# A change to a kernel

A Trainium2 kernel in raw Bass. Each change is traced through the code before it is run; then its result is given, and at the end why.

## The inputs

From the reference program:

~~~python
D_MODEL = 1024
BATCH = 1
SEQ = 256
DEPTH = 2
A_HEAD_DIM = 64
A_HEADS = D_MODEL // A_HEAD_DIM
DILATED_PAIRS = ((128, 1), (512, 4), (2048, 16))
DBLK = 128
MLA_HEADS = D_MODEL // 64
Q_RANK = 3 * D_MODEL // 8
KV_RANK = D_MODEL // 4
NOPE_DIM = 64
ROPE_DIM = 32
QK_DIM = NOPE_DIM + ROPE_DIM
V_DIM = 64
QBLK = 128
ROPE_THETA = 10000.0
N_EXPERTS = 64
N_GROUPS = 8
TOPK_GROUPS = 4
TOP_K = 6
EXPERT_DIM = D_MODEL // 4
SHARED_DIM = D_MODEL // 4
ROUTED_SCALE = 2.5
EXPERT_BLOCK = 256
NORM_EPS = 1e-6
kernel_name = 'yoco_dilated_mla_moe_adaln_block'
_drawn_inputs = setup_inputs
def setup_inputs(seed: int = 0) -> dict:
    key = jax.random.key(seed)
    ks = jax.random.split(key, 40)
    ctr = [0]
    def nxt():
        ctr[0] += 1
        return ks[ctr[0] - 1]
    f32 = jnp.float32
    D = D_MODEL
    n_a, n_b = _layer_split()
    def w(shape, fan_in, scale=1.0):
        return jax.random.normal(nxt(), shape, f32) * (scale * fan_in ** -0.5)
    def gain(shape):
        return 1.0 + 0.05 * jax.random.normal(nxt(), shape, f32)
    def small(shape, s):
        return s * jax.random.normal(nxt(), shape, f32)
    x = jax.random.normal(nxt(), (BATCH, SEQ, D), f32)
    c = jax.random.normal(nxt(), (BATCH, D), f32)
    pos = (jnp.arange(SEQ, dtype=jnp.int32)[None, :]
           + jax.random.randint(nxt(), (BATCH, 1), 0, 64, dtype=jnp.int32))
    return {
        'x': x, 'c': c, 'pos': pos,
        'ada_w': w((DEPTH, D, 6 * D), D, 0.5),
        'ada_b': small((DEPTH, 6 * D), 0.05),
        'norm1_g': gain((DEPTH, D)),
        'norm2_g': gain((DEPTH, D)),
        'a_w_qkv': w((n_a, D, 3 * A_HEADS * A_HEAD_DIM), D),
        'a_q_norm': gain((n_a, A_HEAD_DIM)),
        'a_k_norm': gain((n_a, A_HEAD_DIM)),
        'a_w_o': w((n_a, A_HEADS * A_HEAD_DIM, D), A_HEADS * A_HEAD_DIM),
        'kv_ada_w': w((D, 2 * D), D, 0.5),
        'kv_ada_b': small((2 * D,), 0.05),
        'kv_norm_g': gain((D,)),
        'kv_w_down': w((D, KV_RANK + ROPE_DIM), D),
        'kv_latent_norm': gain((KV_RANK,)),
        'kv_w_uk': w((KV_RANK, MLA_HEADS * NOPE_DIM), KV_RANK),
        'kv_w_uv': w((KV_RANK, MLA_HEADS * V_DIM), KV_RANK),
        'kv_k_norm': gain((QK_DIM,)),
        'b_w_dq': w((n_b, D, Q_RANK), D),
        'b_q_latent_norm': gain((n_b, Q_RANK)),
        'b_w_uq': w((n_b, Q_RANK, MLA_HEADS * QK_DIM), Q_RANK),
        'b_q_norm': gain((n_b, QK_DIM)),
        'b_w_o': w((n_b, MLA_HEADS * V_DIM, D), MLA_HEADS * V_DIM),
        'moe_w_router': w((DEPTH, D, N_EXPERTS), D),
        'moe_router_bias': small((DEPTH, N_EXPERTS), 0.01),
        'moe_w_gate_up': w((DEPTH, N_EXPERTS, D, 2 * EXPERT_DIM), D),
        'moe_w_down': w((DEPTH, N_EXPERTS, EXPERT_DIM, D), EXPERT_DIM),
        'moe_shared_gate_up': w((DEPTH, D, 2 * SHARED_DIM), D),
        'moe_shared_down': w((DEPTH, SHARED_DIM, D), SHARED_DIM),
    }
def setup_inputs(seed=0):
    import zlib
    import numpy as np
    out = dict(_drawn_inputs(seed))
    spreads = {}
    factors = {'kv_norm_g': 4.284,
     'kv_latent_norm': 3.358,
     'kv_k_norm': 5.584,
     'b_q_latent_norm': 4.97,
     'b_q_norm': 7.57}
    for name, (base, spread) in spreads.items():
        noise = np.random.default_rng([zlib.crc32(name.encode()), seed]).standard_normal(out[name].shape)
        drawn = base * np.exp(spread * noise) if base else spread * noise
        out[name] = __import__('jax').numpy.asarray(drawn.astype(out[name].dtype))
    for name, factor in factors.items():
        out[name] = (out[name] * factor).astype(out[name].dtype)
    return out
~~~

## The kernel

This version passes the check below. Parts that the changes do not touch are left out, as marked.

~~~python
import itertools
from contextlib import ExitStack
import numpy as np
import concourse.bass as bass
from concourse import mybir
P = 128
F32 = mybir.dt.float32
F32R = mybir.dt.float32r
I32 = mybir.dt.int32
ALU = mybir.AluOpType
ACT = mybir.ActivationFunctionType
AX_X = mybir.AxisListType.X
N = 256
NT = N // P
D = 1024
KT = D // P
H = 16
HD = 64
QR = 384
KVR = 256
ROPE = 32
QK = HD + ROPE
QW = 4 * QK
# ... lines 24 to 32 left out
ADA = 4 * 512
# ... lines 34 to 43 left out
PASSES, PARTS, RANK_OF = [], [], []
# ... lines 45 to 47 left out
    for rank, width in parts:
# ... lines 49 to 54 left out
        for s0 in range(0, width, tile):
# ... lines 56 to 76 left out
NP = len(PASSES)
# ... lines 78 to 84 left out
EARLY_UNITS = ((("gu", 0, 0), 8), (("gu", 1, 0), 9), (("gu", 0, 1), 0), (("gu", 1, 1), 1), (("gu", 2, 0), 2), (("gu", 3, 0), 3),
               (("dn", 0, 0), 10), (("dn", 1, 0), 11))
# ... lines 87 to 89 left out
ROUTER_UNIT = 17
# ... lines 91 to 117 left out
        for item in loads[-1]:
# ... lines 119 to 124 left out
UNIT, USERS, LOADS = assign_units()
# ... lines 126 to 167 left out
def build(nc: bass.Bass, t: dict, out: bass.AP):
    with ExitStack() as ctx:
        sems = {}
        def sem(name):
            if name not in sems:
                sems[name] = ctx.enter_context(nc.semaphore(name))
            return sems[name]
        def sb(name, shape, dt=F32, scope=ctx):
            return scope.enter_context(nc.sbuf_tensor(name, shape, dt))
        bank = [ctx.enter_context(nc.psum_tensor(f"bank{i}", [P, 512], F32)) for i in range(8)]
        x = sb("x", [P, NT, D])
        xn = sb("xn", [P, NT, D])
        hT = sb("hT", [P, KT, N])
# ... lines 181 to 195 left out
        csilu = sb("csilu", [P, KT])
# ... lines 197 to 200 left out
        small = sb("small", [P, 64])
# ... lines 202 to 219 left out
            ada_row = sb("ada_row", [P, 512], scope=att)
# ... lines 221 to 233 left out
                acc = sb("acc", [P, ADA], scope=heads)
            with ExitStack() as second:
                q_sb = sb("q_sb", [P, NT, H, QK], scope=second)
                k_sb = sb("k_sb", [P, NT, H, QK], scope=second)
                kpe = sb("kpe", [P, NT, ROPE], scope=second)
# ... lines 239 to 253 left out
            def hs_row(r):
                return hs_rs[:, r, :, :].rearrange("p t h -> p (t h)")
# ... lines 256 to 298 left out
        junk = sb("junk", [P, D])
# ... lines 300 to 303 left out
        def rows_loads():
            loads_a, loads_b = [], []
            for name in ("ada_b", "norm1_g", "norm2_g", "kv_ada_b", "kv_norm_g", "b_q_latent_norm", "kv_latent_norm"):
                r0, r1 = VR[name]
                src = t[name]
                if len(src.shape) == 2:
                    src = src.rearrange("l (k p) -> (l k) p", p=P)
                else:
                    src = src.rearrange("(k p) -> k p", p=P)
                tile, off, to = (rows_a, 0, loads_a) if r0 < P else (rows_b, P, loads_b)
                to.append((tile[r0 - off:r1 - off, :], src))
            for name, n, reps in (("a_q_norm", HD, 2), ("a_k_norm", HD, 2), ("b_q_norm", QK, 1), ("kv_k_norm", QK, 1)):
                src = t[name] if len(t[name].shape) == 2 else t[name].rearrange("(a n) -> a n", a=1)
# ... lines 317 to 322 left out
        def chunk(name, src, k, n):
            chunks.append((name, src, k, n))
        def by_rows(w):
            return w.rearrange("(k p) n -> p k n", p=P)
        def ada_chunks(g, k0, k1):
            for k in range(k0, k1):
                src, j = (t["ada_w"][g // 3], g % 3) if g < 6 else (t["kv_ada_w"], 0)
                chunk(("ada", g, k), src.rearrange("(p k) n -> p k n", k=KT)[:, k:k + 1, j * ADA:(j + 1) * ADA], 1, ADA)
# ... lines 331 to 337 stand in the diff
            ada_chunks(g, 0, KT)
        for l in range(2):
# ... lines 340 to 352 stand in the diff
            def wo_chunk(j):
                chunk(("wo", l, j), wo[:, :, j * 256:(j + 1) * 256], KT, 256)
            def sgu_chunk(j):
                chunk(("sgu", l, j), sgu[:, :, j * 256:(j + 1) * 256], KT, 256)
# ... lines 357 to 374 left out
        number = {c[0]: i for i, c in enumerate(chunks)}
        def ring_of(i):
            return (i + 4) % RING
        unit_at, xg = [], []
        for l in range(2):
# ... lines 380 to 382 left out
            unit_at.append(halves + [w_gu_x[:, h, :] for h in range(2)] + [w.rearrange("p f n -> p (f n)") for w in w_dn_0]
                           + [xn[:, :, :].rearrange("p t n -> p (t n)"), ring[:, free[0], :], ring[:, a, :], ring[:, b, :],
                              hT[:, :, :].rearrange("p k n -> p (k n)"),
                              gate_all[:, 0:2, :].rearrange("p a d -> p (a d)")])
            xg.append([ring[:, r, :].rearrange("p (k c) -> p k c", k=KT) for r in free[1:]])
# ... lines 388 to 402 stand in the diff
                eng.wait_ge(sem("shared_done"), l + 1)
            elif kind == "gu":
                eng.wait_ge(sem(f"gu_done{l}"), 2 * PASS_OF[j] + 1 + half)
            else:
                eng.wait_ge(sem(f"down_done{l}"), 2 * PASS_OF[j] + 2)
# ... lines 408 to 411 left out
        def freed(eng, name):
            i = number[name]
            eng.wait_ge(sem(f"chunk_used{ring_of(i)}"), i // RING + 1)
# ... lines 415 to 431 left out
        def link(eng, ins):
            s = sem("chain_" + eng[0])
            eng[1] += 1
            ins.then_inc(s, 1)
            eng[2].wait_ge(s, eng[1])
        block = ctx.enter_context(nc.Block())
        @block.sync
        def _(sp):
            def load_chunks(names):
                for name in names:
                    i = number[name]
                    _, src, k, n = chunks[i]
                    if i >= RING:
                        sp.wait_ge(sem(f"chunk_used{ring_of(i)}"), i // RING)
                    sp.dma_start(slot(name), src).then_inc(sem(f"chunk_in{ring_of(i)}"), 16)
# ... lines 447 to 457 left out
            def unit_load(l, item, e=None):
# ... lines 459 to 461 left out
                if before >= 0:
                    wait_read(sp, l, USERS[u][before])
# ... lines 464 to 471 left out
                if item == SHARED:
                    dst, src = down_of(l, item), by_rows(t["moe_shared_down"][l])
                elif kind == "gu":
                    dst, src = gu_half(l, j, half), gu_src[l](e)[:, half * KT // 2:(half + 1) * KT // 2, :]
                else:
                    dst, src = down_of(l, item), dn_src[l](e)
                sp.dma_start(dst, src).then_inc(sem(f"unit_in{u}"), 16)
            def last_down(l, item, e, f):
                u = UNIT[item]
                if f == 0:
                    wait_read(sp, l, USERS[u][USERS[u].index(item) - 1])
                sp.dma_start(down_of(l, item)[:, f:f + 1, :], dn_src[l](e)[:, f:f + 1, :])\
                  .then_inc(sem(f"unit_in{u}" if f == 0 else "last_in"), 16)
            def fixed_loads(l, items):
                for item, _ in items:
                    unit_load(l, item, item[1])
            gu_all = t["moe_w_gate_up"].rearrange("l e (p k) n -> l p e k n", p=P)
            dn_all = t["moe_w_down"].rearrange("l e (p k) n -> l p e k n", p=P)
# ... lines 490 to 496 stand in the diff
                    sp.dma_start(x[:, :, :], t["x"].rearrange("b (t p) d -> p (b t) d", p=P)).then_inc(sem("x_in"), 16)
                    for j in range(4):
                        by_p = t["ada_w"][0].rearrange("(p k) n -> p k n", k=KT)
# ... lines 500 to 505 left out
                    for dst, src in ROWS_B:
                        sp.dma_start(dst, src).then_inc(sem("rows_b_in"), 16)
# ... lines 508 to 541 left out
                    sp.dma_start(ropeg[:, 0, :], t["b_q_norm"][0:1, HD:QK].broadcast_to([P, ROPE])).then_inc(sem("router_in"), 16)
# ... lines 543 to 546 left out
                    fixed_loads(0, EARLY_UNITS[6:8])
                    load_chunks([("sgu", 0, 1)])
                    done = cut[0]
# ... lines 550 to 563 stand in the diff
                    done = cut[l]
                sp.wait_ge(sem("x_part"), 8 * l + 4)
                sp.wait_ge(sem("ada_sums"), SUMS_TURN[ADA_IN_WO[l]])
                fixed_loads(l, LATE_UNITS)
                fixed_loads(l, LAST_UNITS)
                sp.wait_ge(sem("order"), l + 1)
                for items in LOADS:
                    index = {j: sp.value_load(tab_i[0:1, j:j + 1], min_val=0, max_val=E - 1)
                             for j in sorted({j for _, j, _ in items if j != "shared"})}
                    for item in items:
                        if items is LOADS[-1] and item[0] == "dn":
                            last_down(l, item, index[item[1]], 0)
                        else:
                            unit_load(l, item, index.get(item[1]))
                    if items is LOADS[-1]:
# ... lines 579 to 588 stand in the diff
                trips = sp.value_load(tab_i[0:1, ITEMS:ITEMS + 1], min_val=NP, max_val=NP + OVER // 2)
                with sp.If(trips > NP):
                    with sp.Fori(NP, trips) as p:
                        sp.wait_ge(sem(f"gu_done{l}"), 2 * p)
                        sp.wait_ge(sem(f"down_done{l}"), 2 * p)
                        for u in range(2):
                            e = sp.value_load(tab_i[0:1, bass.ds(2 * p + (E + u - 2 * NP), 1)], min_val=0, max_val=E - 1)
                            sp.dma_start(w_gu_0[u][:, :, :], gu_src[l](e)).then_inc(sem(f"over_in{l}"), 16)
# ... lines 597 to 607 stand in the diff
                sp.wait_ge(sem("x_part"), 13 + half)
                sp.wait_ge(sem("x_act"), 1 + half)
# ... lines 610 to 612 left out
        def _(pe):
            def use(name):
                i = number[name]
                pe.wait_ge(sem(f"chunk_in{ring_of(i)}"), 16 * (i // RING + 1))
                return slot(name)
            def used(name, ins):
                ins.then_inc(sem(f"chunk_used{ring_of(number[name])}"), 1)
            def mm(o, a, b, first, last):
                return nc.tensor.matmul(o, a, b, start=first, stop=last)
            def tr(o, a, rows=P):
                return nc.tensor.transpose(o, a, const("ident")[0:rows, 0:rows])
            def fill(n, w=None, b=5):
# ... lines 625 to 632 stand in the diff
                    for kk in range(2):
                        for ti in range(NT):
                            k = 2 * j + kk
                            last = tr(bank[j][:, kk * N + ti * P:kk * N + (ti + 1) * P], xn[:, ti, k * P:(k + 1) * P])
                    last.then_inc(sem("xT_ps"), 1)
                if n == 3:
# ... lines 639 to 649 stand in the diff
            def ada_sums(g):
# ... lines 651 to 662 stand in the diff
            def ada_steps(g, k0, k1):
                if k0 == 0:
                    pe.wait_ge(sem("mod_sb"), ADA_TURN[g])
# ... lines 666 to 672 left out
            def gate_half(n, half, b=7):
                g = GATE_GROUP[n]
                q = 2 * (n % 2) + half
                pe.wait_ge(sem("mod_sb"), ADA_TURN[g] + 1)
# ... lines 677 to 680 left out
            def attention(l, q_of, k_of):
                heads, pairs = H * l, H // 2 * l
                def scores(g):
                    if g >= 2:
                        pe.wait_ge(sem("s_ready"), heads + 2 * g - 2)
# ... lines 686 to 689 left out
                def p_transposes(h):
                    pe.wait_ge(sem("p_norm"), heads + h + 1)
                    if h >= 2:
                        pe.wait_ge(sem("pT_sb"), heads + h - 1)
# ... lines 694 to 905 left out
                pe.wait_ge(sem("order"), l + 1)
# ... lines 907 to 985 left out
                    pe.wait_ge(sem("hT_dve"), 1)
# ... lines 987 to 1002 left out
                pe.wait_ge(sem("row_sb"), j + 1)
# ... lines 1004 to 1007 left out
                pe.wait_ge(sem("hT_dve"), j + 1)
# ... lines 1009 to 1025 left out
            pe.wait_ge(sem("csilu"), 1)
# ... lines 1027 to 1076 left out
            pair = lambda tt: (lambda h: tt[HD * (h % 2):HD * (h % 2) + HD, h // 2, :])
            attention(0, pair(qT), pair(kT))
# ... lines 1079 to 1114 stand in the diff
            pe.wait_ge(sem("lat_n"), 2)
            for kk in range(3):
                for ti in range(NT):
# ... lines 1118 to 1136 stand in the diff
                    if g >= 2:
                        pe.wait_ge(sem("mT_act" if side == 0 else "mT_dve"), g - 1)
                    for hh_ in range(2):
                        for ti in range(NT):
                            last = tr(bank[b + g % 2][0:QK, hh_ * N + ti * P:hh_ * N + (ti + 1) * P],
# ... lines 1142 to 1155 stand in the diff
        @block.scalar
        def _(act):
            A = ["act", 0, act]
            def after(name):
                freed(act, name)
            def copy(o, i, **kw):
                return nc.scalar.activation(o, i, ACT.Copy, **kw)
# ... lines 1163 to 1165 left out
            for dst, src in ROWS_A:
                act.dma_start(dst, src).then_inc(sem("rows_in"), 16)
            act.wait_ge(sem("c_in"), 16)
            nc.scalar.activation(csilu[:, :], c_col[:, :], ACT.Silu).then_inc(sem("csilu"), 1)
            def norm_root(n):
                if n == 0:
                    act.wait_ge(sem("x_in"), 16)
                    act.wait_ge(sem("const_in"), 16)
                    for ti in range(NT):
                        link(A, nc.scalar.activation(hT[:, 0:D // N, :].rearrange("p k n -> p (k n)"), x[:, ti, :], ACT.Square,
                                                     accum_out=small[:, ti:ti + 1]))
                elif n == 2:
                    for half in range(2):
                        for ti in range(NT):
                            act.wait_ge(sem("x_part"), 4 * n - 3 + 2 * half + ti)
                            nc.scalar.activation(squares[:, 2 * ti + half, :], x[:, ti, half * 512:(half + 1) * 512], ACT.Square,
                                                 accum_out=part_sums[:, ti, half:half + 1]).then_inc(sem("sq_part"), 1)
                else:
                    for c in range(4):
                        act.wait_ge(sem("x_part"), 4 * n - 3 + c)
                        for ti in range(NT):
                            last = nc.scalar.activation(squares[:, c, ti * N:(ti + 1) * N], x[:, ti, c * N:(c + 1) * N], ACT.Square,
                                                        accum_out=part_sums[:, ti, c:c + 1])
# ... lines 1189 to 1196 left out
            def ada_rows(g):
                if g in SUMS_TURN:
                    act.wait_ge(sem("ada_sums"), SUMS_TURN[g])
                if g == 6:
                    after(("ada", g, KT - 1))
                copy(row_of[g][:, :], bank[7][:, :]).then_inc(sem("row_sb"), 1)
# ... lines 1203 to 1214 left out
                        last.then_inc(sem("hT_act"), 1)
# ... lines 1216 to 1306 left out
            for j in range(4):
                act.wait_ge(sem("ada_0_used"), j + 1)
                copy(ada_row[:, :], bank[7][:, :]).then_inc(sem("row_sb"), 1)
            for c in range(12):
# ... lines 1311 to 1316 left out
                if c < 8:
# ... lines 1318 to 1320 left out
                    nc.scalar.activation(sq[:, c % 2, :], bank[QKV_BANK[c % 5]][:, :], ACT.Square).then_inc(sem("sq"), 1)
# ... lines 1322 to 1324 left out
                if c >= 4:
                    b = c - 4
                    act.wait_ge(sem("qkT_ps"), b + 1)
                    src = bank[4 + b % 2][:, :]
# ... lines 1329 to 1331 left out
                    else:
                        copy(kT[:, 2 * b - 8:2 * b - 6, :].rearrange("p k n -> p (k n)"), src).then_inc(sem("qkT_sb"), 1)
            ada_rows(2)
            attention(0)
            norm(1, ((1, 24, hT),))
# ... lines 1337 to 1355 stand in the diff
            for kk in range(3):
# ... lines 1357 to 1380 stand in the diff
            after(("uv", 1, 0))
            for ti in range(NT):
                copy(v_sb[:, ti, 512:1024], bank[4 + 2 * ti + 1][:, :]).then_inc(sem("up_act"), 1)
            for g in range(8):
# ... lines 1385 to 1392 stand in the diff
        @block.vector
        def _(dve):
            V = ["dve", 0, dve]
            v = nc.vector
            def after(name):
                freed(dve, name)
            def flat(a):
                return a.rearrange("p a b -> p (a b)")
            v.memset(gate_all[:, 0, 0:N], 0.0).then_inc(sem("bank_zero"), 1)
            v.memset(bank[7][:, :], 0.0).then_inc(sem("bank_zero"), 1)
            def modulation(g, a=None, s0=None, gain=None):
                bias = col("kv_ada_b", 0, 16) if g == 6 else col("ada_b", 16 * g, 16)
                dve.wait_ge(sem("ada_ps"), ADA_TURN[g] + 1)
                v.tensor_tensor(mod[:, 16 * g:16 * g + 16], bank[7][:, 0:16], bias, ALU.add).then_inc(sem("mod_sb"), 1)
                dve.wait_ge(sem("mod_sb"), ADA_TURN[g] + 1)
# ... lines 1408 to 1415 left out
            def ada_step(g, k):
                i = number[("ada", g, k)]
                if k == 0 and g != 1:
                    dve.wait_ge(sem("ada_sums"), SUMS_TURN[g] - 1)
                dve.wait_ge(sem(f"chunk_in{ring_of(i)}"), 16 * (i // RING + 1))
                w = slot(("ada", g, k))[:, 0, :]
                if k == 0:
                    ins = v.tensor_scalar(acc[:, :], w, csilu[:, 0:1], None, ALU.mult)
                else:
                    ins = v.scalar_tensor_tensor(out=acc[:, :], in0=w, scalar=csilu[:, k:k + 1], in1=acc[:, :], op0=ALU.mult,
# ... lines 1426 to 1442 stand in the diff
                    v.tensor_reduce(small[:, 0:2], part_sums[:, :, 0:2 if n == 2 else 4], AX_X, ALU.add).then_inc(sem("x_ss"), 1)
                dve.wait_ge(sem("x_rt"), n + 1)
                link(V, v.reciprocal(small[:, 4:6], small[:, 2:4]))
# ... lines 1446 to 1455 left out
            def norm(n, outs):
                if n != 2:
                    g = ADA_IN_WO[n // 2]
                    dve.wait_ge(sem("ada_sums"), SUMS_TURN[g])
                    v.tensor_copy(row_of[g][:, :], bank[7][:, :]).then_inc(sem("row_sb"), 1)
# ... lines 1461 to 1473 left out
                        last.then_inc(sem("hT_dve"), 1)
# ... lines 1475 to 1613 left out
                v.tensor_copy(tab_i[:, 0:E], bank[1][0:1, 0:E]).then_inc(sem("order"), 1)
# ... lines 1615 to 1724 left out
                last.then_inc(sem("hT_dve"), 1)
# ... lines 1726 to 1732 left out
            dve.wait_ge(sem("csilu"), 1)
# ... lines 1734 to 1737 left out
            for c in range(12):
# ... lines 1739 to 1760 left out
                if c < 8:
# ... lines 1762 to 1770 left out
                    v.tensor_tensor(qkn[:, c % 4, :].rearrange("p (g d) -> p g d", d=HD),
                                    bank[QKV_BANK[c % 5]][:, :].rearrange("p (g d) -> p g d", d=HD),
                                    srs[:, c, :].unsqueeze(2).broadcast_to([P, 8, HD]), ALU.mult).then_inc(sem("qkv_sb"), 1)
# ... lines 1774 to 1779 left out
            attention(0)
# ... lines 1781 to 1799 stand in the diff
            gain_q = ropeg[:, 0, :].rearrange("p (a r) -> p a r", a=2)
            for n, (f, a) in enumerate(((cos, 0), (sin, 1), (sin, 0), (cos, 1))):
                last = v.tensor_tensor(rope_q[:, n, :, :], f, gain_q[:, a:a + 1, :].broadcast_to([P, NT, half_r]), ALU.mult)
            link(V, last)
            def rotate(a, b, fs, shape):
# ... lines 1805 to 1808 left out
                for n, (m, f) in enumerate(zip((a, b, a, b), fs)):
                    last = v.tensor_tensor(r[n], m, f, ALU.mult)
# ... lines 1811 to 1829 stand in the diff
                dve.wait_ge(sem("qk_rt"), j + 2)
                r = slice(8 * j, 8 * j + 8)
                link(V, v.reciprocal(hs_row(4)[:, r], hs_row(2)[:, r]))
                qj = q_sb[:, :, 4 * j:4 * j + 4, :]
                v.tensor_tensor(qj, qj, hs_row(4)[:, r].rearrange("p (t h) -> p t h", t=NT).unsqueeze(3)
                                .broadcast_to([P, NT, 4, QK]), ALU.mult).then_inc(sem("qk_norm"), 1)
            def k_norm():
                dve.wait_ge(sem("qk_rt"), 1)
                link(V, v.reciprocal(hs_row(5), hs_row(3)))
                for ti in range(NT):
                    for half in range(2):
                        hs = slice(8 * half, 8 * half + 8)
                        v.tensor_tensor(k_sb[:, ti, hs, 0:HD], bank[4 + 2 * ti + half][:, :].rearrange("p (h d) -> p h d", d=HD),
                                        hs_rs[:, 5, ti, hs].unsqueeze(2).broadcast_to([P, 8, HD]), ALU.mult)
                    last = v.tensor_tensor(k_sb[:, ti, :, HD:QK], kpe[:, ti:ti + 1, :].broadcast_to([P, H, ROPE]),
# ... lines 1845 to 1858 stand in the diff
                       [rope_q[:, n, :, :].unsqueeze(2).broadcast_to([P, NT, 4, half_r]) for n in range(4)], [P, NT, 4, half_r])
            q_norm(3)
            after(("uv", 1, 0))
            for ti in range(NT):
                v.tensor_copy(v_sb[:, ti, 0:512], bank[4 + 2 * ti][:, :]).then_inc(sem("up_dve"), 1)
# ... lines 1864 to 1869 stand in the diff
            gate_half(3, 0)
# ... lines 1871 to 1892 left out
~~~

## The check

Each version is built for the chip and then run in the instruction-level simulator with its race detector on. The run must end, and the outputs must be finite and agree with the reference within bounds. A version can fail by a data race, a semaphore race, a deadlock, NaN or inf, wrong values, a read of memory that it has not written, or a refusal by the build. The simulator fills memory that was never written with NaN and refuses most reads of bytes that still belong to an earlier tile. The race detector takes semaphore waits and drains, with what follows from them, as order. Queue order serves between TensorE's matmuls and transposes, except in the row-tile case below; on another engine it does not order a compute instruction's write after an earlier compute instruction's read, whatever the distance. It also counts as data races, when nothing orders them, two engines on one PSUM bank and 32-partition quadrant, reads included; two matmuls from different row tiles of one tiling mode into one bank and quadrant; and two Pool instructions in which different Q7 cores both read or both write the same 16 partitions, the cores being counted from each operand's start partition. A wait on an engine's compute instruction covers its earlier compute instructions. Most reads of SBUF or PSUM bytes last written under another tensor's name are refused, padding included.

## Change 1, to the kernel above

~~~diff
--- before.py
+++ after.py
@@ -331,7 +331,10 @@
         ADA_IN_WO = (3, 5)
         ADA_TURN = {1: 4, 2: 5, 6: 6, 3: 7, 4: 8, 5: 9}
         AMP_TURN = {1: 5, 2: 7, 3: 8}
-        SUMS_TURN = {1: 1, 2: 2, 3: 3, 4: 4, 5: 5}
+        SUMS_TURN = {1: 1, 2: 2, 3: 3, 4: 5, 5: 6}
+        PART_SUMS = 4
+        ROW_TURN = {1: 4, 2: 5, 6: 6, 3: 7, 4: 9, 5: 10}
+        PART_ROW = 8
         GATES_BY = {1: 0, 2: 2, 6: 4, 4: 4, 3: 4, 5: 6}
         GATE_GROUP = (1, 2, 4, 5)
         for g in (1, 2, 6):
@@ -340,13 +343,11 @@
             if l == 1:
                 kvd = by_rows(t["kv_w_down"])
                 dq = by_rows(t["b_w_dq"][0])
-                chunk(("kvd", 1, 0), kvd[:, :, 0:KVR], KT, KVR)
-                chunk(("dq", 1, 0), dq[:, :, 0:256], KT, 256)
-                chunk(("kvd", 1, 1), kvd[:, :, KVR:KVR + ROPE], KT, ROPE)
-                chunk(("dq", 1, 1), dq[:, :, 256:QR], KT, QR - 256)
+                chunk(("dq", 1, 1), dq[:, KT // 2:KT, :], KT // 2, QR)
+                chunk(("dq", 1, 0), dq[:, 0:KT // 2, :], KT // 2, QR)
                 chunk(("uk", 1, 0), by_rows(t["kv_w_uk"]), 2, D)
-                for j in range(4):
-                    chunk(("uq", 1, j), by_rows(t["b_w_uq"][0])[:, :, j * QW:(j + 1) * QW], 3, QW)
+                chunk(("kvd", 1, 1), kvd[:, KT // 2:KT, :], KT // 2, KVR + ROPE)
+                chunk(("kvd", 1, 0), kvd[:, 0:KT // 2, :], KT // 2, KVR + ROPE)
                 chunk(("uv", 1, 0), by_rows(t["kv_w_uv"]), 2, D)
             wo = by_rows(t["a_w_o"][0] if l == 0 else t["b_w_o"][0])
             sgu = by_rows(t["moe_shared_gate_up"][l])
@@ -388,15 +389,20 @@
             if l == 0:
                 xg_rings = free[1:]
                 unit_of_ring = {free[0]: 13, a: 14, b: 15}
-        ADA_4_UNIT = (11, 8, 9, 0, 1, 2, 3, 10)
+        ADA_4_UNIT = (16, 17, 9, 4, 5, 11, 6, 8)
+        ADA_4_PE, ADA_4_ACC = 4, 5
         ada_4 = [unit_at[1][u] for u in ADA_4_UNIT]
+        UQ_UNIT = (0, 1, 2, 10)
+        uq_w = [unit_at[1][u][:, 0:3 * QW].rearrange("p (k n) -> p k n", k=3) for u in UQ_UNIT]
+        def wait_between(eng, u):
+            eng.wait_ge(sem(f"unit_in{u}"), 16 * (len(USERS[u]) + 1))
         def gu_half(l, j, half):
             return unit_at[l][UNIT[("gu", j, half)]].rearrange("p (k n) -> p k n", k=KT // 2)
         def down_of(l, item):
             return unit_at[l][UNIT[item]].rearrange("p (f n) -> p f n", f=FE // P)
         def wait_unit(eng, l, item):
             u = UNIT[item]
-            eng.wait_ge(sem(f"unit_in{u}"), 16 * (l * (len(USERS[u]) + (u in ADA_4_UNIT)) + USERS[u].index(item) + 1))
+            eng.wait_ge(sem(f"unit_in{u}"), 16 * (l * (len(USERS[u]) + (u in ADA_4_UNIT + UQ_UNIT)) + USERS[u].index(item) + 1))
         def wait_read(eng, l, item):
             kind, j, half = item
             if item == SHARED:
@@ -490,7 +496,7 @@
             gu_src = [lambda e, l=l: gu_all[l][:, bass.ds(e, 1), :, :].rearrange("p e k n -> p (e k) n") for l in range(2)]
             dn_src = [lambda e, l=l: dn_all[l][:, bass.ds(e, 1), :, :].rearrange("p e k n -> p (e k) n") for l in range(2)]
             order = [c[0] for c in chunks]
-            cut = [number[("kvd", 1, 0)], len(order)]
+            cut = [number[("dq", 1, 1)], len(order)]
             done = 0
             for l in range(2):
                 if l == 0:
@@ -550,14 +556,20 @@
                 else:
                     sp.wait_ge(sem("x_part"), 8)
                     gate_bias(1, 1)
-                    wait_read(sp, 0, USERS[ROUTER_UNIT][-1])
+                    fixed_loads(1, EARLY_UNITS[5:6])
+                    sp.wait_ge(sem("row_sb"), PART_ROW + 1)
                     router_load(1)
-                    load_chunks(order[done:number[("ada", 5, 0)]])
-                    done = number[("ada", 5, 0)]
-                    sp.wait_ge(sem("ada_4_used"), KT)
-                    fixed_loads(1, EARLY_UNITS[0:7])
+                    fixed_loads(1, EARLY_UNITS[1:2])
+                    load_chunks(order[done:done + 2])
+                    sp.wait_ge(sem("ada_4_used"), KT - ADA_4_PE)
+                    fixed_loads(1, EARLY_UNITS[0:1])
+                    load_chunks(order[done + 2:done + 5])
+                    done += 5
                     sp.wait_ge(sem("qk_ss"), 1)
                     wo_last_load(1)
+                    for j, i in enumerate((2, 3, 4, 6)):
+                        sp.wait_ge(sem("uq_ps"), j + 1)
+                        fixed_loads(1, EARLY_UNITS[i:i + 1])
                     sp.wait_ge(sem("ada_sums"), SUMS_TURN[4])
                     fixed_loads(1, EARLY_UNITS[7:8])
                     load_chunks(order[done:cut[l]])
@@ -579,10 +591,25 @@
                         for item in items:
                             if item[0] == "dn":
                                 last_down(l, item, index[item[1]], 1)
+                def ada_4_load(k):
+                    u = ADA_4_UNIT[k]
+                    wait_read(sp, 0, USERS[u][-1])
+                    sp.dma_start(ada_4[k].rearrange("p (a n) -> p a n", a=1),
+                                 t["ada_w"][1].rearrange("(p k) n -> p k n", k=KT)[:, k:k + 1, ADA:2 * ADA])\
+                      .then_inc(sem(f"unit_in{u}"), 16)
+                def unit_ring_load(name):
+                    wait_read(sp, 0, USERS[unit_of_ring[ring_of(number[name])]][-1])
+                    load_chunks([name])
                 if l == 0:
-                    for name in (("kvd", 1, 0), ("dq", 1, 0), ("uk", 1, 0)):
-                        wait_read(sp, l, USERS[unit_of_ring[ring_of(number[name])]][-1])
-                        load_chunks([name])
+                    for k in range(3):
+                        ada_4_load(k)
+                    unit_ring_load(("kvd", 1, 0))
+                    sp.wait_ge(sem("gu_done0"), 2 * (NP - 2))
+                    load_chunks([("kvd", 1, 1)])
+                    ada_4_load(3)
+                    unit_ring_load(("dq", 1, 0))
+                    ada_4_load(4)
+                    unit_ring_load(("dq", 1, 1))
                 sp.wait_ge(sem("table"), l + 1)
                 sp.wait_ge(sem(f"gu_done{l}"), 2 * NP)
                 sp.wait_ge(sem(f"down_done{l}"), 2 * NP)
@@ -597,11 +624,13 @@
                             sp.dma_start(w_dn_0[u], dn_src[l](e)).then_inc(sem(f"over_in{l}"), 16)
                 if l == 0:
                     sp.wait_ge(sem("routed"), 4)
-                    load_chunks([("kvd", 1, 1), ("dq", 1, 1)])
-                    by_p = t["ada_w"][1].rearrange("(p k) n -> p k n", k=KT)
-                    for k in range(KT):
-                        sp.dma_start(ada_4[k].rearrange("p (a n) -> p a n", a=1), by_p[:, k:k + 1, ADA:2 * ADA])\
-                          .then_inc(sem(f"unit_in{ADA_4_UNIT[k]}"), 16)
+                    ada_4_load(5)
+                    load_chunks([("uk", 1, 0)])
+                    for j, u in enumerate(UQ_UNIT):
+                        sp.dma_start(uq_w[j], by_rows(t["b_w_uq"][0])[:, :, j * QW:(j + 1) * QW])\
+                          .then_inc(sem(f"unit_in{u}"), 16)
+                    ada_4_load(6)
+                    ada_4_load(7)
                     done += RING
             for half in range(2):
                 c = slice(half * 512, (half + 1) * 512)
@@ -625,8 +654,18 @@
                 w = cst if w is None else w
                 for _ in range(n):
                     mm(bank[b][:, 0:N], w[:, 0:P], w[:, 0:N], True, True)
+            def ada_4_steps(k0, k1):
+                for k in range(k0, k1):
+                    wait_between(pe, ADA_4_UNIT[k])
+                    for q in range(4):
+                        last = mm(bank[7][32 * q:32 * q + 1, :], csilu[:, k:k + 1], ada_4[k][:, q * 512:(q + 1) * 512], k == 0,
+                                  k == ADA_4_PE - 1)
+                if k1 == ADA_4_PE:
+                    last.then_inc(sem("ada_sums"), 1)
             def norm_transposes(n):
-                fill(8 if n == 2 else 1)
+                if n == 2:
+                    ada_4_steps(0, 3)
+                fill(1)
                 for j in range(4):
                     if j % 2 == 0:
                         pe.wait_ge(sem("xn_ready"), 2 * n + 1 + j // 2)
@@ -639,11 +678,9 @@
                     gate_half(3, 0)
                     gate_half(3, 1, 6)
                 if n == 2:
-                    fill(2)
-                    pe.wait_ge(sem("hT_dve"), 2 * n + 4)
-                    pe.wait_ge(sem("hT_act"), 2 * n)
+                    ada_4_steps(3, ADA_4_PE)
             def ada_columns(g):
-                pe.wait_ge(sem("row_sb"), ADA_TURN[g] + 1)
+                pe.wait_ge(sem("row_sb"), ROW_TURN[g] + 1)
                 for m in range(4):
                     last = mm(bank[7][:, m:m + 13:4], row_of[g][:, m * P:(m + 1) * P], const("quarters"), True, True)
                 last.then_inc(sem("ada_ps"), 1)
@@ -651,12 +688,12 @@
                 pe.wait_ge(sem("mod_sb"), ADA_TURN[g])
                 pe.wait_ge(sem("gate_sb"), GATES_BY[g])
                 if g == 4:
-                    pe.wait_ge(sem("ada_4_used"), KT)
+                    pe.wait_ge(sem("ada_4_used"), KT - ADA_4_PE)
                 else:
                     freed(pe, ("ada", g, KT - 1))
                 if g in ADA_IN_WO:
                     pe.wait_ge(sem("x_part"), 8 * ADA_IN_WO.index(g) + 1)
-                sums = ada_4[0] if g == 4 else acc
+                sums = ada_4[ADA_4_ACC] if g == 4 else acc
                 for q in range(4):
                     last = mm(bank[7][32 * q:32 * q + 1, :], const("ones")[:, 0:1], sums[:, q * 512:(q + 1) * 512], True, True)
                 last.then_inc(sem("ada_sums"), 1)
@@ -1079,36 +1116,33 @@
             norm_transposes(1)
             experts(0)
             norm_transposes(2)
-            def down_to(name, b, n):
-                w = use(name)
-                src = hkvT if name[0] == "kvd" else hT
+            def down_half(name, j, src, b, n):
+                w = use((name, 1, j))
                 for ti in range(NT):
-                    for k in range(KT):
-                        last = mm(bank[b][:, ti * n:(ti + 1) * n], src[:, k, ti * P:(ti + 1) * P], w[:, k, :],
-                                  k == 0, k == KT - 1)
-                used(name, last)
+                    for kk in range(KT // 2):
+                        last = mm(bank[b + ti][:, 0:n], src[:, j * KT // 2 + kk, ti * P:(ti + 1) * P], w[:, kk, :],
+                                  j == 0 and kk == 0, j == 1 and kk == KT // 2 - 1)
+                used((name, 1, j), last)
             def up_row(src, w, kn, n, ti, banks):
                 for half, b in enumerate(banks):
                     for k in range(kn):
                         last = mm(bank[b][:, 0:n], src[:, k, ti * P:(ti + 1) * P], w[:, k, half * n:(half + 1) * n],
                                   k == 0, k == kn - 1)
                 return last
-            def up(name, src, kn, n, banks):
-                w = use(name)
-                for ti in range(NT):
-                    last = up_row(src, w, kn, n, ti, banks[ti])
-                used(name, last)
-            down_to(("kvd", 1, 0), 4, KVR)
-            down_to(("kvd", 1, 1), 5, ROPE)
+            for j in range(2):
+                pe.wait_ge(sem("hT_dve"), 7 + j)
+                pe.wait_ge(sem("hT_act"), 3 + j)
+                down_half("kvd", j, hkvT, 4, KVR + ROPE)
+            pe.wait_ge(sem("row_sb"), PART_ROW + 1)
             pe.wait_ge(sem("hT_dve"), 10)
             pe.wait_ge(sem("hT_act"), 6)
-            down_to(("dq", 1, 0), 6, 256)
+            down_half("dq", 0, hT, 6, QR)
             pe.wait_ge(sem("lat_n"), 1)
             for kk in range(2):
                 for ti in range(NT):
                     last = tr(bank[0][:, kk * N + ti * P:kk * N + (ti + 1) * P], lat_kv[:, ti, kk * P:(kk + 1) * P])
             last.then_inc(sem("latT_ps"), 1)
-            down_to(("dq", 1, 1), 7, QR - 256)
+            down_half("dq", 1, hT, 6, QR)
             pe.wait_ge(sem("latT_sb"), 1)
             w_uk = use(("uk", 1, 0))
             up_row(lat_kvT, w_uk, 2, 512, 0, (4, 5))
@@ -1118,19 +1152,21 @@
                     last = tr(bank[1 + kk // 2][:, (kk % 2) * N + ti * P:(kk % 2) * N + (ti + 1) * P],
                               lat_q[:, ti, kk * P:(kk + 1) * P])
             last.then_inc(sem("latT_ps"), 1)
-            pe.wait_ge(sem("lat_raw"), 2)
             used(("uk", 1, 0), up_row(lat_kvT, w_uk, 2, 512, 1, (6, 7)))
             pe.wait_ge(sem("latT_sb"), 2)
             for j in range(4):
                 if j >= 2:
-                    pe.wait_ge(sem("up_dve"), j - 1)
-                    pe.wait_ge(sem("up_act"), j - 1)
-                b = 2 * (j % 2)
-                up(("uq", 1, j), lat_qT, 3, QW, ((b,), (b + 1,)))
+                    pe.wait_ge(sem("up_act"), 2 * j - 2)
+                wait_between(pe, UQ_UNIT[j])
+                for ti in range(NT):
+                    last = up_row(lat_qT, uq_w[j], 3, QW, ti, (2 * (j % 2) + ti,))
+                last.then_inc(sem("uq_ps"), 1)
             pe.wait_ge(sem("qk_norm"), 1)
-            up(("uv", 1, 0), lat_kvT, 2, 512, ((4, 5), (6, 7)))
-            pe.wait_ge(sem("up_dve"), 4)
-            pe.wait_ge(sem("up_act"), 4)
+            w_uv = use(("uv", 1, 0))
+            for ti in range(NT):
+                last = up_row(lat_kvT, w_uv, 2, 512, ti, (4 + 2 * ti, 5 + 2 * ti))
+            used(("uv", 1, 0), last)
+            pe.wait_ge(sem("up_act"), 8)
             for g in range(8):
                 pe.wait_ge(sem("qk_norm"), g // 2 + 2)
                 for side, (src, b) in enumerate(((q_sb, 0), (k_sb, 2))):
@@ -1142,14 +1178,14 @@
                                       src[:, ti, 2 * g + hh_, :])
                     last.then_inc(sem("mT_ps"), 1)
                 if g == 3:
-                    pe.wait_ge(sem("up_act"), 6)
+                    pe.wait_ge(sem("up_act"), 10)
                     ada_sums(4)
                 if g == 6:
                     ada_columns(4)
             pe.wait_ge(sem("mT_act"), 8)
             pe.wait_ge(sem("mT_dve"), 8)
-            pe.wait_ge(sem("up_dve"), 6)
-            pe.wait_ge(sem("up_act"), 6)
+            pe.wait_ge(sem("up_dve"), 2)
+            pe.wait_ge(sem("up_act"), 10)
             attention(1, lambda h: qT[0:QK, h, :], lambda h: kT[0:QK, h, :])
             norm_transposes(3)
             experts(1)
@@ -1337,19 +1373,22 @@
             experts(0)
             root_table(2)
             norm(2, ((4, 96, hkvT), (2, 48, hT)))
-            act.wait_ge(sem("lat_raw"), 1)
+            act.wait_ge(sem("ada_sums"), PART_SUMS)
+            copy(ada_row[:, :], bank[7][:, :]).then_inc(sem("row_sb"), 1)
+            after(("kvd", 1, 1))
             for ti in range(NT):
-                nc.scalar.activation(junk[:, 512 + ti * ROPE:512 + (ti + 1) * ROPE], kpe[:, ti, :], ACT.Square, accum_out=small[:, 12 + ti:13 + ti])
-                link(A, nc.scalar.activation(junk[:, 0:KVR], lat_kv[:, ti, :], ACT.Square, accum_out=small[:, 8 + ti:9 + ti]))
+                nc.scalar.activation(junk[:, 512 + ti * ROPE:512 + (ti + 1) * ROPE], bank[4 + ti][:, KVR:KVR + ROPE], ACT.Square,
+                                     accum_out=small[:, 12 + ti:13 + ti])
+                link(A, nc.scalar.activation(junk[:, 0:KVR], bank[4 + ti][:, 0:KVR], ACT.Square, accum_out=small[:, 8 + ti:9 + ti]))
             nc.scalar.activation(small[:, 14:16], small[:, 8:10], ACT.Sqrt, bias=eps_c, scale=1.0 / KVR)\
                 .then_inc(sem("lat_rt"), 1)
             act.wait_ge(sem("latT_ps"), 1)
             for kk in range(2):
                 last = copy(lat_kvT[:, kk, :], bank[0][:, kk * N:(kk + 1) * N], scale=col("kv_latent_norm", kk))
             last.then_inc(sem("latT_sb"), 1)
-            act.wait_ge(sem("lat_raw"), 2)
+            after(("dq", 1, 1))
             for ti in range(NT):
-                link(A, nc.scalar.activation(junk[:, 0:QR], lat_q[:, ti, :], ACT.Square, accum_out=small[:, 10 + ti:11 + ti]))
+                link(A, nc.scalar.activation(junk[:, 0:QR], bank[6 + ti][:, 0:QR], ACT.Square, accum_out=small[:, 10 + ti:11 + ti]))
             nc.scalar.activation(small[:, 16:18], small[:, 10:12], ACT.Sqrt, bias=eps_c, scale=1.0 / QR)\
                 .then_inc(sem("lat_rt"), 1)
             act.wait_ge(sem("latT_ps"), 2)
@@ -1357,24 +1396,28 @@
                 last = copy(lat_qT[:, kk, :], bank[1 + kk // 2][:, (kk % 2) * N:(kk % 2 + 1) * N],
                             scale=col("b_q_latent_norm", kk))
             last.then_inc(sem("latT_sb"), 1)
-            after(("uk", 1, 0))
             for ti in range(NT):
+                if ti == 1:
+                    after(("uk", 1, 0))
                 for half in range(2):
                     last = nc.scalar.activation(xn[:, ti, half * 512:(half + 1) * 512], bank[4 + 2 * ti + half][:, :], ACT.Square)
-            last.then_inc(sem("qk_sq"), 1)
+                last.then_inc(sem("qk_sq"), 1)
             def qk_root(n):
                 act.wait_ge(sem("qk_ss"), n + 1)
                 r = slice(0, 32) if n == 0 else slice(8 * n - 8, 8 * n)
                 nc.scalar.activation(hs_row(3 if n == 0 else 2)[:, r], hs_row(1 if n == 0 else 0)[:, r], ACT.Sqrt, bias=eps_c,
                                      scale=1.0 / QK).then_inc(sem("qk_rt"), 1)
+            qk_root(0)
+            act.wait_ge(sem("ada_4_used"), 3)
             for j in range(4):
-                after(("uq", 1, j))
+                act.wait_ge(sem("uq_ps"), j + 1)
                 heads = slice(4 * j, 4 * j + 4)
-                copy(q_sb[:, 1, heads, :], bank[2 * (j % 2) + 1][:, 0:QW].rearrange("p (h d) -> p h d", d=QK))\
-                    .then_inc(sem("up_act"), 1)
-                qk_root(j)
-                act.wait_ge(sem("up_act"), 1 + j)
-                act.wait_ge(sem("up_dve"), 1 + j)
+                for ti in range(NT):
+                    copy(q_sb[:, ti, heads, :], bank[2 * (j % 2) + ti][:, 0:QW].rearrange("p (h d) -> p h d", d=QK))\
+                        .then_inc(sem("up_act"), 1)
+                if j:
+                    qk_root(j)
+                act.wait_ge(sem("up_act"), 2 * j + 2)
                 nc.scalar.activation(junk[:, 0:2 * QW].rearrange("p (t h d) -> p t h d", t=NT, d=QK), q_sb[:, :, heads, :],
                                      ACT.Square).then_inc(sem("qk_sq"), 1)
             qk_root(4)
@@ -1385,8 +1428,6 @@
                 act.wait_ge(sem("mT_ps"), 2 * g + 1)
                 copy(qT[0:QK, 2 * g:2 * g + 2, :].rearrange("p k n -> p (k n)"), bank[g % 2][0:QK, :], scale=qk_gain[0:QK, 1:2])\
                     .then_inc(sem("mT_act"), 1)
-                if g == 4:
-                    ada_rows(4)
             attention(1)
             norm(3, ((3, 72, hT),))
             experts(1)
@@ -1426,17 +1467,18 @@
                                                  op1=ALU.add)
                 ins.then_inc(sem(f"chunk_used{ring_of(i)}"), 1)
                 after(("ada", g, k))
-            def ada_4_steps(k0, k1):
-                for k in range(k0, k1):
-                    u = ADA_4_UNIT[k]
-                    dve.wait_ge(sem(f"unit_in{u}"), 16 * (len(USERS[u]) + 1))
-                    if k == 0:
-                        ins = v.tensor_scalar(ada_4[0], ada_4[0], csilu[:, 0:1], None, ALU.mult)
-                    else:
-                        ins = v.scalar_tensor_tensor(out=ada_4[0], in0=ada_4[k], scalar=csilu[:, k:k + 1], in1=ada_4[0],
-                                                     op0=ALU.mult, op1=ALU.add)
-                    ins.then_inc(sem("ada_4_used"), 1)
-                    dve.wait_ge(sem("ada_4_used"), k + 1)
+            def ada_4_step(k):
+                wait_between(dve, ADA_4_UNIT[k])
+                acc_4, w = ada_4[ADA_4_ACC], ada_4[k]
+                if k == ADA_4_PE:
+                    ins = v.tensor_scalar(w, w, csilu[:, k:k + 1], None, ALU.mult)
+                elif k == ADA_4_ACC:
+                    ins = v.scalar_tensor_tensor(out=acc_4, in0=w, scalar=csilu[:, k:k + 1], in1=ada_4[ADA_4_PE], op0=ALU.mult,
+                                                 op1=ALU.add)
+                else:
+                    ins = v.scalar_tensor_tensor(out=acc_4, in0=w, scalar=csilu[:, k:k + 1], in1=acc_4, op0=ALU.mult, op1=ALU.add)
+                ins.then_inc(sem("ada_4_used"), 1)
+                dve.wait_ge(sem("ada_4_used"), k + 1 - ADA_4_PE)
             def norm_scale(n):
                 if n:
                     dve.wait_ge(sem("sq_part"), 4 * n)
@@ -1781,19 +1823,18 @@
             norm(1, ((1, 24, hT),))
             experts(0)
             norm(2, ((4, 96, hkvT), (2, 48, hT)))
-            ada_4_steps(0, 4)
-            after(("kvd", 1, 0))
-            link(V, v.tensor_copy(flat(lat_kv[:, :, :]), bank[4][:, :]))
+            ada_4_step(4)
             after(("kvd", 1, 1))
-            v.tensor_copy(flat(kpe[:, :, :]), bank[5][:, 0:NT * ROPE]).then_inc(sem("lat_raw"), 1)
-            ada_4_steps(4, 5)
-            def latent_norm(n, lat, s0):
+            for ti in range(NT):
+                v.tensor_copy(kpe[:, ti, :], bank[4 + ti][:, KVR:KVR + ROPE])
+            def latent_norm(n, lat, s0, b, width):
                 dve.wait_ge(sem("lat_rt"), n + 1)
                 link(V, v.reciprocal(small[:, s0 + 4:s0 + 6], small[:, s0:s0 + 2]))
                 for ti in range(NT):
-                    last = v.tensor_scalar(lat[:, ti, :], lat[:, ti, :], small[:, s0 + 4 + ti:s0 + 5 + ti], None, ALU.mult)
+                    last = v.tensor_scalar(lat[:, ti, :], bank[b + ti][:, 0:width], small[:, s0 + 4 + ti:s0 + 5 + ti], None, ALU.mult)
                 last.then_inc(sem("lat_n"), 1)
-            latent_norm(0, lat_kv, 14)
+            latent_norm(0, lat_kv, 14, 4, KVR)
+            ada_4_step(5)
             dve.wait_ge(sem("sines"), 1)
             sin, cos = sincos[:, 0, :, :], sincos[:, 1, :, :]
             half_r = ROPE // 2
@@ -1811,19 +1852,17 @@
                 link(V, last)
                 v.tensor_tensor(a, r[0], r[1], ALU.subtract)
                 link(V, v.tensor_tensor(b, r[2], r[3], ALU.add))
-            dve.wait_ge(sem("lat_rt"), 1)
             link(V, v.tensor_tensor(kpe[:, :, :], kpe[:, :, :], ropeg[:, 1:2, :].broadcast_to([P, NT, ROPE]), ALU.mult))
             rotate(kpe[:, :, 0:half_r], kpe[:, :, half_r:ROPE], (cos, sin, sin, cos), [P, NT, half_r])
-            ada_4_steps(5, 7)
+            ada_4_step(6)
             after(("dq", 1, 1))
-            link(V, v.tensor_copy(lat_q[:, :, 0:256], bank[6][:, :].rearrange("p (t n) -> p t n", t=NT)))
-            v.tensor_copy(lat_q[:, :, 256:QR], bank[7][:, 0:2 * (QR - 256)].rearrange("p (t n) -> p t n", t=NT))\
-                .then_inc(sem("lat_raw"), 1)
-            latent_norm(1, lat_q, 16)
-            ada_4_steps(7, KT)
-            after(("uk", 1, 0))
-            dve.wait_ge(sem("qk_sq"), 1)
-            link(V, v.tensor_reduce(hs_row(1), xn[:, :, :].rearrange("p t (h d) -> p (t h) d", d=HD), AX_X, ALU.add))
+            latent_norm(1, lat_q, 16, 6, QR)
+            ada_4_step(7)
+            for ti in range(NT):
+                dve.wait_ge(sem("qk_sq"), ti + 1)
+                last = v.tensor_reduce(hs_row(1)[:, ti * H:(ti + 1) * H], xn[:, ti, :].rearrange("p (h d) -> p h d", d=HD), AX_X,
+                                       ALU.add)
+            link(V, last)
             v.tensor_tensor(hs_rs[:, 1, :, :], hs_rs[:, 1, :, :], small[:, 12:14].unsqueeze(2).broadcast_to([P, NT, H]), ALU.add)\
                 .then_inc(sem("qk_ss"), 1)
             def q_norm(j):
@@ -1845,14 +1884,11 @@
                                            hs_rs[:, 5, ti, :].unsqueeze(2).broadcast_to([P, H, ROPE]), ALU.mult)
                 last.then_inc(sem("qk_norm"), 1)
             for j in range(4):
-                after(("uq", 1, j))
-                v.tensor_copy(q_sb[:, 0, 4 * j:4 * j + 4, :], bank[2 * (j % 2)][:, 0:QW].rearrange("p (h d) -> p h d", d=QK))\
-                    .then_inc(sem("up_dve"), 1)
                 if j == 0:
                     k_norm()
                 else:
                     q_norm(j - 1)
-                dve.wait_ge(sem("qk_sq"), j + 2)
+                dve.wait_ge(sem("qk_sq"), j + 3)
                 v.tensor_reduce(hs_row(0)[:, 8 * j:8 * j + 8], junk[:, 0:2 * QW].rearrange("p (g d) -> p g d", d=QK), AX_X,
                                 ALU.add).then_inc(sem("qk_ss"), 1)
                 rotate(q_sb[:, :, 4 * j:4 * j + 4, HD:HD + half_r], q_sb[:, :, 4 * j:4 * j + 4, HD + half_r:QK],
@@ -1864,6 +1900,10 @@
             for g in range(8):
                 dve.wait_ge(sem("mT_ps"), 2 * g + 2)
                 v.tensor_copy(flat(kT[0:QK, 2 * g:2 * g + 2, :]), bank[2 + g % 2][0:QK, :]).then_inc(sem("mT_dve"), 1)
+                if g == 4:
+                    dve.wait_ge(sem("ada_sums"), SUMS_TURN[4])
+                    dve.wait_ge(sem("row_sb"), PART_ROW + 1)
+                    v.tensor_tensor(ada_row[:, :], bank[7][:, :], ada_row[:, :], ALU.add).then_inc(sem("row_sb"), 1)
             modulation(4)
             attention(1)
             norm(3, ((3, 72, hT),))
~~~

### Trace

1. The diff, hunk by hunk.
 - Turn tables: `SUMS_TURN` gets a slot for a partial sum, and `PART_SUMS`, `ROW_TURN` and `PART_ROW` are new.
 - Chunk list: kvd and dq are split along K, and the uq chunks leave the ring.
 - Units: `ADA_4_UNIT` changes, `UQ_UNIT`, `uq_w` and `wait_between` are new, and the extra count in `wait_unit` now covers `UQ_UNIT` too.
 - Sync loads: the layer 1 order changes, and ada_4 and kvd/dq loads move earlier in layer 0.
 - TensorE: `ada_4_steps` goes into bank 7, `down_half` into banks 4..7, and `uq_ps` replaces the chunk counts.
 - ScalarE: partial row copy, squares straight from PSUM, and all q copies.
 - VectorE: `ada_4_step`, kpe copy and latent norms straight from PSUM, and the final row add.

2. Do the row counts agree? `row_sb` takes 4 increments for group 0, then groups 1, 2, 6 and 3 bring it to 8. ScalarE's partial copy makes 9 and VectorE's add makes 10. `ada_columns(4)` waits `ROW_TURN[4] + 1` = 10, and group 5 waits 11. `ada_sums` reads 3 after group 3, 4 after the partial sum, 5 after group 4 and 6 after group 5. These match `PART_SUMS = 4` and the new `SUMS_TURN`.

3. Do the ring slots still match their units? The old code takes five chunks before `done += RING`, so `RING` is 5. The old unit-ring chunks were at offsets 0, 1 and 4 (kvd0, dq0, uk), and offsets 2 and 3 waited for `routed`. In the new order the offsets are dq1 0, dq0 1, uk 2, kvd1 3, kvd0 4. `unit_ring_load` is called for kvd0, dq0 and dq1, at offsets 4, 1 and 0, which are the same unit rings. uk waits for `routed`. kvd1, in a gather ring, waits `gu_done0 >= 2 * (NP - 2)`, not `routed`. Which gather buffer the last two passes and the overflow loop use is in lines left out, so that load stays unjudged.

4. Is ada_4 overwritten too soon? Its units are 16 (hT), 17 (gate_all), 9, 4, 5, 11, 6, 8.
 - k = 0 sits in hT. TensorE reads it in `ada_4_steps(0, 3)`, ahead of the transposes that raise `xT_ps`, which must precede norm 2's hT writes.
 - k = 1 and k = 2 are followed by `sem("row_sb"), PART_ROW + 1` before the router load and the unit 9 load.
 - Unit 8 (k = 7) waits `ada_4_used` 4, equal to `KT - ADA_4_PE`.
 - Unit 11 (the accumulator) waits `ada_sums` 5.
 `wait_between` waits 16 * (users + 1), and the layer 1 counts include the same extra load. The target of `gate_bias` is left out.

5. Is the accumulation on bank 7 sound? For k = 0..3 each quarter q writes row 32q with start only at k = 0 and stop at k = 3. The Trainium skill's PSUM page says a `first_mm` clears its bank over the quadrants written, so the four open groups, in four quadrants, do not clear each other. `fill(1)` goes to bank 5 and the transposes to banks 0..3. The first dq matmul into bank 7 comes after `pe.wait_ge(sem("row_sb"), PART_ROW + 1)`, hence after ScalarE's copy. Release of bank 7 by layer 0's experts is in lines left out.

6. `down_half("kvd", j, hkvT, 4, KVR + ROPE)` writes `bank[b + ti][:, 0:n]`: bank 4 for ti = 0 and bank 5 for ti = 1, 288 of 512 columns. Start is at j = 0, kk = 0 and stop at j = 1, kk = 3, one group per bank. The last matmul of j = 1 raises `chunk_used` for ("kvd", 1, 1).

7. Who reads banks 4 and 5 next? ScalarE runs `after(("kvd", 1, 1))`, then for ti = 0 reads `bank[4][:, 256:288]` and `bank[4][:, 0:256]`, and for ti = 1 the same two ranges of bank 5. VectorE runs `after(("kvd", 1, 1))`, then `v.tensor_copy(kpe[:, ti, :], bank[4 + ti][:, KVR:KVR + ROPE])`, reading bank 4 and then bank 5. Both cover all 128 partitions.
 Is there an order between the two engines? In the old code ScalarE waited `lat_raw`, raised by VectorE after its copies; both that wait and that increment are removed. `freed` waits one `chunk_used` value, raised by TensorE, and both engines pass it at the same value.

8. Can another wait order them? ScalarE's preceding waits are `ada_sums` 4 and the kvd chunk; its `link` calls involve only its own chain. VectorE's preceding `ada_4_step(4)` waits `unit_in5` and its own `ada_4_used` 1. VectorE first waits on ScalarE's result in `latent_norm`, at `lat_rt`, after both kpe copies have been issued. ScalarE waits for nothing that VectorE raises after those copies until its squares are done. For the first trip, ScalarE's reads of bank 4 and VectorE's copy out of bank 4 are therefore unordered either way, and likewise for bank 5.

9. Does it matter that both only read? The check counts two engines on one bank and quadrant, reads included. The Trainium skill's PSUM page likewise measures a ScalarE read against a VectorE read as raising `PSUM_COLLISION`, same bytes or not. The pair stands as a conflict in all four quadrants of banks 4 and 5.

10. Does the same happen for dq? VectorE waits `dq` and then `lat_rt` 2 in `latent_norm(1, ...)` before reading banks 6 and 7, and ScalarE raises that after its squares. For kvd the later `latent_norm(0, ...)` reads are ordered as well. Only the kpe copies lack the order. For uk, VectorE's `k_norm` waits `qk_rt` 1, which follows ScalarE's squares. For uq only ScalarE reads, since both `ti` copies are on it; TensorE's reuse of banks 0..3 waits `up_act` 2j - 2, that is 2 at j = 2 and 4 at j = 3, matching two copies per j.

11. Do the remaining counts close? `qk_sq` is 2 after the two k squares, and VectorE waits j + 3 for the q squares: 3 at j = 0 and 6 at j = 3. `up_act` ends at 8 + 2 = 10 and `up_dve` at 2, as TensorE waits. No cycle shows: the `uq_ps` waits on the sync queue follow loads already issued.

12. Forecast: the counts and most buffer handovers hold, and the early kvd1 load is only a possible fault. The unordered ScalarE squares and VectorE kpe copies on banks 4 and 5 are unordered on every schedule, so the race detector should report a PSUM bank conflict there.

Verdict before the run: it fails with a data race (chance of passing: 6 in 100).

### Result

The version failed with a data race.

~~~text
PsumBankConflict: PSUM bank conflict (core 0): Activation READ(bank4) and the earlier DVE READ(bank4) both use PSUM bank 4, partitions 0-31, and nothing orders them: the earlier instruction is DVE instruction #572 and engine Activation is only synchronized with DVE instructions through #566.
Prior Instruction I-11529 : DVE TensorCopy wait:S[chunk_used4]>=9 out=[dt.float32@kpe_set:[[64, 128], [1, 32]]] in=[dt.float32@bank4_set+256:[[512, 128], [1, 32]]] 
Current Instruction I-9987 : ACT Activation wait:S[chunk_used4]>=9 out=[dt.float32@junk_set+512:[[1024, 128], [1, 32]], dt.float32@small_set+12:[[64, 128], [1, 1]]] in=[dt.float32@bank4_set+256:[[512, 128], [1, 32]], 0, 1, 0] func=ActivationFunctionType.Square 
~~~

## Trying a fix

Steps 7 and 8 found this fault: DVE #572 is the `kpe` copy at ti = 0, and the Activation is the first `Square` of `bank[4]`. Both pass only `chunk_used4` >= 9. VectorE needs `lat_rt` 1 before those copies, which also orders bank 5.

~~~diff
--- before.py
+++ after.py
@@ -1826,4 +1826,5 @@
             ada_4_step(4)
             after(("kvd", 1, 1))
+            dve.wait_ge(sem("lat_rt"), 1)
             for ti in range(NT):
                 v.tensor_copy(kpe[:, ti, :], bank[4 + ti][:, KVR:KVR + ROPE])
~~~

The `Sqrt` that raises `lat_rt` follows all four squares, so both `kpe` copies come after every ScalarE read of banks 4 and 5. `lat_n` still follows the copies before TensorE reuses the banks. `latent_norm` already waited for the same count right after them, so no cycle or new count arises. The remaining risk is a second fault, hidden so far: the early `kvd` load, or a unit or overlaid buffer whose lines are left out. Chance of passing: 77 in 100.

The patched version passed the check.

The run confirms that the added wait clears the conflict on banks 4 and 5 and that no second fault showed in the check; the patched version was not run on a chip. The patch cures the fault and keeps the change. It gives up overlap: the copy from bank 4 also waits for the squares of bank 5. Having ScalarE copy `kpe` from PSUM itself would be another place to mend it.

## Why change 1 failed

Two engines on one PSUM bank and 32-partition quadrant conflict, reads included; the rule is in the check and in the Trainium skill's PSUM page. Before the change VectorE was the only reader of the kvd results in PSUM, and ScalarE waited `lat_raw` before squaring the SBUF copies.

That page's measured read against read returned mostly wrong data, so a chip is exposed whenever the reads overlap; this kernel was not run on one.

The trace in hindsight. The forecast was right. Step 7 decided it by setting the two engines' equal waits beside the removed `lat_raw`; steps 8 and 9 closed the order and the read-against-read rule, and all three hold. Steps 3, 4 and 5 left the kvd1 load's gather ring, the target of `gate_bias` and the release of bank 7 to lines left out. Step 3's ring size is inferred from `done += RING`. The step 12 doubt, the early kvd1 load, stands unchanged in the patched version, so the checker found no fault there.

To carry over. When a change makes two engines read a matmul result straight from PSUM in place of an SBUF copy, check that a wait orders their reads of each bank and quadrant, since a shared wait on the producing matmul orders neither against the other.
